# A change to a kernel

A Trainium2 kernel in raw Bass. Each change is traced through the code before it is run; then its result is given, and at the end why.

## The inputs

From the reference program:

~~~python
D_MODEL = 1024
BATCH = 1
SEQ = 512
DEPTH = 1
DEC_BATCH = 8
DEC_SEQ = 1
PAST_LEN = 4096
PAGE_SIZE = 128
MIX_WIDTH = D_MODEL
ATTN_WIDTH = MIX_WIDTH // 2
CONV_CH = MIX_WIDTH - ATTN_WIDTH
DIFF_HEADS = 4
V_DIM = ATTN_WIDTH // DIFF_HEADS
QK_DIM = V_DIM // 2
QK_COLS = DIFF_HEADS * 2 * QK_DIM
IN_COLS = 2 * QK_COLS + ATTN_WIDTH + 2 * CONV_CH
CONV_K = 31
ROPE_THETA = 10000.0
Q_BLOCK = 128
N_EXPERTS = 32
TOP_K = 4
D_FF = D_MODEL
SWIGLU_LIMIT = 7.0
SWIGLU_ALPHA = 1.702
EPS = 1e-6
NEG = -1e30
kernel_name = "hymba_conformer_diffattn_moe_step"
_drawn_inputs = setup_inputs
def setup_inputs(seed: int = 0) -> dict:
    key = jax.random.key(seed)
    it = iter(list(jax.random.split(key, 32)))
    f32 = jnp.float32
    def nrm(shape, scale):
        return scale * jax.random.normal(next(it), shape, f32)
    n_pages = PAST_LEN // PAGE_SIZE
    n_used = DEC_BATCH * n_pages
    n_phys = n_used + max(1, n_used // 4)
    x_prompt = nrm((BATCH, SEQ, D_MODEL), 1.0)
    x_sample = nrm((DEC_BATCH, DEC_SEQ, D_MODEL), 1.0)
    cache_k = nrm((DEPTH, n_phys, PAGE_SIZE, DIFF_HEADS, 2, QK_DIM), 1.0)
    cache_v = nrm((DEPTH, n_phys, PAGE_SIZE, DIFF_HEADS, V_DIM), 1.0)
    state_conv = nrm((DEPTH, DEC_BATCH, CONV_K - 1, CONV_CH), 0.5)
    page_table = jax.random.permutation(next(it), n_phys)[:n_used].reshape(DEC_BATCH, n_pages).astype(jnp.int32)
    return {
        "x_prompt": x_prompt,
        "x_sample": x_sample,
        "cache_k": cache_k,
        "cache_v": cache_v,
        "state_conv": state_conv,
        "page_table": page_table,
        "norm1_w": 1.0 + nrm((DEPTH, D_MODEL), 0.02),
        "w_in": nrm((DEPTH, D_MODEL, IN_COLS), D_MODEL ** -0.5),
        "q_norm_w": 1.0 + nrm((DEPTH, QK_DIM), 0.02),
        "k_norm_w": 1.0 + nrm((DEPTH, QK_DIM), 0.02),
        "lambda_q1": nrm((DEPTH, QK_DIM), 0.1),
        "lambda_k1": nrm((DEPTH, QK_DIM), 0.1),
        "lambda_q2": nrm((DEPTH, QK_DIM), 0.1),
        "lambda_k2": nrm((DEPTH, QK_DIM), 0.1),
        "subln_w": 1.0 + nrm((DEPTH, V_DIM), 0.02),
        "conv_w": nrm((DEPTH, CONV_K, CONV_CH), CONV_K ** -0.5),
        "conv_b": nrm((DEPTH, CONV_CH), 0.01),
        "conv_ln_g": 1.0 + nrm((DEPTH, CONV_CH), 0.02),
        "conv_ln_b": nrm((DEPTH, CONV_CH), 0.01),
        "w_out": nrm((DEPTH, MIX_WIDTH, D_MODEL), MIX_WIDTH ** -0.5),
        "norm2_w": 1.0 + nrm((DEPTH, D_MODEL), 0.02),
        "router_w": nrm((DEPTH, D_MODEL, N_EXPERTS), D_MODEL ** -0.5),
        "router_b": nrm((DEPTH, N_EXPERTS), 0.01),
        "w_gate_up": nrm((DEPTH, N_EXPERTS, D_MODEL, 2 * D_FF), D_MODEL ** -0.5),
        "b_gate_up": nrm((DEPTH, N_EXPERTS, 2 * D_FF), 0.01),
        "w_down": nrm((DEPTH, N_EXPERTS, D_FF, D_MODEL), D_FF ** -0.5),
        "b_down": nrm((DEPTH, N_EXPERTS, D_MODEL), 0.01),
    }
def setup_inputs(seed=0):
    import zlib
    import numpy as np
    out = dict(_drawn_inputs(seed))
    spreads = {}
    factors = {'b_gate_up': 8.0, 'b_down': 8.0}
    for name, (base, spread) in spreads.items():
        noise = np.random.default_rng([zlib.crc32(name.encode()), seed]).standard_normal(out[name].shape)
        drawn = base * np.exp(spread * noise) if base else spread * noise
        out[name] = jnp.asarray(drawn.astype(out[name].dtype))
    for name, factor in factors.items():
        out[name] = (out[name] * factor).astype(out[name].dtype)
    return out
~~~

## The kernel

This version passes the check below. Parts that the changes do not touch are left out, as marked.

~~~python
import math
import numpy as np
import concourse.bass as bass
from concourse import mybir
from contextlib import ExitStack
P = 128
D = 1024
KT = D // P
SEQ, NB = 512, 8
TOK = SEQ + NB
TILES = SEQ // P
H, C, QD, VD = 4, 2, 64, 128
HC = H * C
AW = H * VD
CH = 512
CT = CH // P
TAPS = 31
PAGES, PAGE = 32, 128
GP = 2
NG = PAGES // GP
RING = 4
VRING = 8
V_FEW = 32
LEAD = 4
IN_COLS = 2560
E, TOPK, F = 32, 4, 1024
PAIRS = TOK * TOPK
CAP = P
OVF = PAIRS // CAP
BLOCKS = E + OVF
TCOLS = BLOCKS + 2
KEPT = 2
UNUSED = 1 << 20
FIRST_KEY = float(1 << 16)
LIMIT, ALPHA = 7.0, 1.702
EPS = 1e-6
NEG = -1e30
SM_SCALE = QD ** -0.5
LAM_INIT = 0.8 - 0.6 * math.exp(0.0)
class Chain:
    def __init__(self, eng, sem, base=0):
        self.eng, self.sem, self.base, self.n = eng, sem, base, 0
    def link(self, ins):
        self.n += 1
        ins.then_inc(self.sem, 1)
        self.eng.wait_ge(self.sem, self.base + self.n)
def hybrid_step(nc, x_prompt, x_sample, cache_k, cache_v, state_conv, page_table, norm1_w, w_in,
# ... lines 48 to 53 left out
    ACT = mybir.ActivationFunctionType
    ALU = mybir.AluOpType
    X = mybir.AxisListType.X
    ctx = ExitStack()
    with ctx:
        def sb(name, shape, dt=fp32):
            return ctx.enter_context(nc.sbuf_tensor(name, shape, dt))
        def sem(name):
            return ctx.enter_context(nc.semaphore(name))
        SLOT = 4096
# ... lines 64 to 147 left out
        pair = ctx.enter_context(nc.psum_tensor("pair", [P, 1024], fp32))
        PS = [pair[:, 0:512], pair[:, 512:1024]] + [
            ctx.enter_context(nc.psum_tensor(f"bank{i}", [P, 512], fp32)) for i in range(2, 8)]
# ... lines 151 to 156 left out
        y_sb = k_T[:, 2:4, :].rearrange("p a n -> p (a n)")
# ... lines 158 to 205 left out
        TAIL = [1, 2, 3, 4, 0]
        UNITS = H * TILES
        ALL = 1 << 20
        SCHEDULE = []
        def plan(part, *weights, values=0, both=False):
            SCHEDULE.extend((part, w, w if both else values) for w in weights)
# ... lines 212 to 284 left out
        USES = {"P": {1: "TT", 2: "A", 4: "A", 6: "A", 8: "A", 10: "A", 12: "TT", 13: "T"}, "C": {0: "TTTT"},
# ... lines 286 to 299 left out
        def logits_bank(u):
            return U if u == TILES - 1 else M
        def rows_of(s):
            return NB if s == 0 else P
        def tail_no(s):
            return TAIL.index(s)
# ... lines 306 to 356 left out
        (counts_done, meta_out, bias_in, gathered, y_scattered, pair_done) = [sem(n) for n in (
             "counts_done", "meta_out", "bias_in", "gathered", "y_scattered",
             "pair_done")]
# ... lines 360 to 364 left out
        def after(eng, s, value):
            if isinstance(value, int) and value <= 0:
                return
            eng.wait_ge(s, value)
        def t_view(bank, n):
            return bank[:, :].rearrange("p (i n) -> p i n", n=P)[:, :, 0:n]
        def h_T_of(part):
            return h_T2 if part[0] == "P" and part[1] % 2 else h_T
        def first_sum(j):
            c0 = 20 + H * (j // H % 2) + j % H
            return stq[:, c0:c0 + 1]
        L_COLS = [(0, SEQ // 2), (SEQ // 2, SEQ // 2 + NB)]
# ... lines 377 to 379 left out
        def pieces(s, dst, k):
            if s:
                return [(dst, A[k % 2][:, :])]
            return [(dst[:, q * P:(q + 1) * P], A[k % 2][32 * q:32 * q + NB, 0:P]) for q in range(4)]
        def filled(full, k):
            return full[k % 2], k // 2 + 1
        V_START = 6
        V_OF_STEP = {V_START + g: (g - 1, g) if g % 2 else () for g in range(NG)}
        def groups_of(b, g):
            if g < V_START:
                b, g = b - 1, g + NG
            return [b * NG + gg for gg in V_OF_STEP[g]] if 0 <= b < NB else []
# ... lines 392 to 407 left out
        V_TAIL = NB * NG - RING
        def v_of(m):
            if m >= V_TAIL:
                return k_ring[:, m - V_TAIL]
            return (v_ring if m < V_FEW or m % VRING < RING else v_more)[:, m % RING]
        def v_loaded(m):
            if m >= V_TAIL:
                return k_full[m - V_TAIL], 16 * GP * (V_TAIL // RING + 2)
            if m < V_FEW:
                return v_full[m % RING], 16 * GP * (m // RING + 1)
            r, n = m % VRING, (m - V_FEW) // VRING + 1
            return v_full[r], 16 * GP * (n + (V_FEW // RING if r < RING else 0))
        def v_before(m):
            if m < V_FEW + RING:
                return m - RING
            return m - VRING if m >= V_FEW + VRING else -1
        FOLD, HALF = 4, SEQ // 2
        ROUNDS = (TAPS + 1) // FOLD
        COLS = HALF + FOLD - 1
        tap_w = w_slot[4].rearrange("p (c j n) -> p c j n", c=CT, j=ROUNDS)
        part_sums = [w_slot[3][:, n * 4 * COLS:(n + 1) * 4 * COLS].rearrange("p (r n) -> p r n", r=4) for n in range(2)]
        def conv_banks(half, ct):
            a_ks, t_ks = a_no[("V", half)][2 * ct:2 * ct + 2], t_no[("V", half)][2 * ct:2 * ct + 2]
            return [(A, a_full, a_free, k) for k in a_ks] + [(T, t_full, t_free, k) for k in t_ks]
        CHUNK_SLOT = [0, 3, 4, 5, 1, 2]
        gu_chunk = [w_slot[CHUNK_SLOT[c]].rearrange("p (k n) -> p k n", k=2) for c in range(4)]
        first_gu = gu_chunk[0:2] + [v_flat.rearrange("p (k n) -> p k n", k=2),
                                    mix[:, 0:SLOT].rearrange("p (k n) -> p k n", k=2)]
        OUT_ORDER = [TILES] + list(range(TILES))
        TERMS = len(OUT_ORDER) * TOPK
# ... lines 438 to 440 left out
        def _(sp):
# ... lines 442 to 449 left out
            def load_group(dst, done, cache, n):
                sp.load(page_regs, pages_sb[0:1, n * GP:(n + 1) * GP])
                for p in range(GP):
                    page = sp.snap(page_regs[p], min_val=0, max_val=cache.shape[0] - 1)
                    sp.dma_start(dst[:, p, :], cache[bass.ds(page, 1)].rearrange("a p n -> (a p) n")).then_inc(done, 16)
            def load_keys(n):
                after(sp, kred_done, n + 1 - RING)
                load_group(k_ring[:, n % RING], k_full[n % RING], kc, n)
            def load_values(m):
                if m == V_TAIL - VRING:
                    sp.wait_ge(kred_done, NB * NG)
                    for r in range(RING):
                        load_group(k_ring[:, r], k_full[r], vc, V_TAIL + r)
                if m < V_TAIL:
                    after(sp, pv_done, v_before(m) + 1)
                    load_group(v_of(m), v_loaded(m)[0], vc, m)
            def load_q(b):
                sp.dma_start(q_b[:, b % 2, :], q_rows[b].partition_broadcast(P)).then_inc(qb_in, 16)
            def key_step(b, g):
                n = b * NG + g
                if n + RING < NB * NG:
                    load_keys(n + RING)
                if g == NG - 1 and b + 2 < NB:
                    sp.wait_ge(kred_done, n + 1)
                    load_q(b + 2)
# ... lines 475 to 493 left out
            def part_p(s):
                yield
                if s == 1:
                    for m in range(RING):
                        load_values(m)
                yield from [None] * 4
                if s == TILES:
                    sp.wait_ge(*filled(a_full, a_no[("P", TILES)][0]))
                    for m in range(V_FEW + RING, V_FEW + VRING):
                        load_values(m)
            run_with_samples(key_step, value_step, {part: part_p(part[1]) if part[0] == "P" else iter(())
                                                    for part in a_no})
            def load_chunk(c, e, chunk=gu_chunk):
                if c < 4:
                    src = w_gate_up[0][bass.ds(e, 1), :, :].rearrange(
                        "a (p k) n -> (a p) k n", p=P)[:, 2 * c:2 * c + 2, :]
                    sp.dma_start(chunk[c], src).then_inc(w_full[c], 16)
                else:
                    q = c - 4
                    src = w_down[0][bass.ds(e, 1), q * 512:(q + 1) * 512, :].rearrange(
                        "a (p k) n -> (a p) k n", p=P)
                    sp.dma_start(dn_chunk[q], src).then_inc(w_full[c], 16)
            def load_gate_up(i, e):
                for c in range(4):
                    sp.wait_ge(w_used[c], i)
                    load_chunk(c, e)
            def load_down(i, e):
                for c in range(4, 6):
                    sp.wait_ge(w_used[c], i)
                    load_chunk(c, e)
# ... lines 524 to 529 left out
            load_chunk(3, e0)
            sp.wait_ge(bias_split, 1)
            load_chunk(2, e0)
            k, n = filled(a_full, a_no[("W", 0)][1])
            sp.wait_ge(k, n)
            for c in range(4, 6):
                load_chunk(c, e0)
            for c in range(2, 4):
                sp.wait_ge(w_full[c], 16)
                load_chunk(c, e1, first_gu)
            sp.wait_ge(gate_done, TILES + 1)
            sp.dma_start(slot_table[0:SEQ * TOPK, :].rearrange("(t p k) o -> p t (k o)", p=P, k=TOPK),
                         gates[:, 0:TILES, :].bitcast(i32)).then_inc(gates_out, 16)
            sp.dma_start(slot_table[SEQ * TOPK:PAIRS, :].rearrange("(p k) o -> p (k o)", k=TOPK),
                         gates[0:NB, TILES, :].bitcast(i32)).then_inc(gates_out, 16)
            def expert_at(i):
                return sp.value_load(e_tab[0:1, bass.ds(i, 1)], min_val=0, max_val=E - 1)
            for c in range(2):
                sp.wait_ge(w_used[c], 1)
# ... lines 549 to 569 left out
            with sp.Fori(0, OVF) as j:
                with sp.If(j < n):
# ... lines 572 to 575 left out
                    load_down(j + E, e)
            sp.wait_ge(y_cleared, 16 * KEPT)
            sp.wait_ge(y_scattered, (n + (E - KEPT)) * 16)
            for u in OUT_ORDER:
                r, m = row0[TAIL[u]], rows_of(TAIL[u])
                c, used = (3, E) if u == TILES else ((2, E), (3, E), (4, E - 1), (5, E - 1))[u]
                sp.wait_ge(w_used[c], used)
                sp.dma_start(out_rows[u][0:m, :],
                             y_rows[r * TOPK:(r + m) * TOPK, :].rearrange("(p k) n -> p (k n)", k=TOPK)
                             ).then_inc(y_loaded[u], 16)
            sp.wait_ge(x2_added, 16 * KEPT)
            for q in range(4, 6):
                sp.wait_ge(w_used[q], E)
# ... lines 589 to 594 left out
        def _(pool):
            V = Chain(pool, pool_step)
# ... lines 597 to 660 left out
            def column(i):
                return pool.value_load(col_tab[0:1, bass.ds(i, 1)], min_val=0, max_val=TCOLS - 1)
            def gather(i, first):
                if not first:
                    pool.wait_ge(xt_full, i * 2)
                pool.wait_ge(slots_done, 1)
                V.link(nc.gpsimd.tensor_copy(g_idx, slot_tok[:, bass.ds(column(i), 1)]))
                pool.reg_add(bound, rows_0, TOK - 1)
                pool.indirect_dma_start(xg[:, :], None, h2_rows[:, :], bass.IndirectOffsetOnAxis(g_idx, 0),
                                        bounds_check=bound, oob_is_err=False).then_inc(gathered, 16)
            def scatter(i, first, kept=0):
                pool.wait_ge(y_front, i + 1)
                pool.wait_ge(y_back, i + 1)
                if not first:
                    pool.wait_ge(y_scattered, (i - kept) * 16)
                V.link(nc.gpsimd.tensor_copy(y_idx, slots[:, bass.ds(column(i), 1)]))
                pool.reg_add(bound, rows_0, PAIRS - 1)
                pool.indirect_dma_start(y_rows[:, :], bass.IndirectOffsetOnAxis(y_idx, 0), y_sb, None,
                                        bounds_check=bound, oob_is_err=False).then_inc(y_scattered, 16)
            pool.wait_ge(exp_done, NB)
            V.link(nc.gpsimd.memset(zeros, 0.0))
            V.link(nc.gpsimd.memset(tail_gate, 0.0))
# ... lines 683 to 686 left out
            pool.wait_ge(meta_out, 2)
            for t in range(KEPT):
                V.link(nc.gpsimd.tensor_copy(tail_idx[:, t:t + 1], slots[:, bass.ds(column(E - KEPT + t), 1)]))
                V.link(nc.gpsimd.tensor_copy(tail_tok[:, t:t + 1], slot_tok[:, bass.ds(column(E - KEPT + t), 1)]))
            pool.reg_add(bound, rows_0, PAIRS - 1)
            for t in range(KEPT):
                pool.indirect_dma_start(y_rows[:, :], bass.IndirectOffsetOnAxis(tail_idx[:, t:t + 1], 0), zeros, None,
                                        bounds_check=bound, oob_is_err=False).then_inc(y_cleared, 16)
# ... lines 695 to 700 left out
            pool.reg_add(bound, rows_0, PAIRS - 1)
            for t in range(KEPT):
                pool.indirect_dma_start(tail_gate[:, t:t + 1].bitcast(i32), None, slot_table[:, :],
                                        bass.IndirectOffsetOnAxis(tail_idx[:, t:t + 1], 0),
# ... lines 705 to 708 left out
                gather(i + 2, False)
                scatter(i - 1, False)
            start += 2 * (E - 3)
            V.base, V.n = start, 0
            gather(E + 1, False)
            for i in range(E - 2, E - KEPT):
                scatter(i, False)
            def add_rows(t, src):
                pool.wait_ge(y_front, E - KEPT + t + 1)
                pool.wait_ge(y_back, E - KEPT + t + 1)
                after(pool, x2_added, 16 * t)
                pool.reg_add(bound, rows_0, TOK - 1)
                pool.indirect_dma_start(x2_rows[:, :], bass.IndirectOffsetOnAxis(tail_tok[:, t:t + 1], 0), src, None,
                                        bounds_check=bound, oob_is_err=False, compute_op=ALU.add
                                        ).then_inc(x2_added, 16)
            pool.wait_ge(x2_out, 16 * (TILES + 1))
            for t in range(KEPT):
                add_rows(t, y_last if t == KEPT - 1 else y_sb)
            start = V.base + V.n
            pool.wait_ge(meta_out, 3)
            n = pool.value_load(n_ovf[0:1, 0:1], min_val=0, max_val=OVF)
            with pool.Fori(0, OVF) as j:
                with pool.If(j < n):
                    V.base, V.n = j * 2 + start, 0
                    pool.wait_ge(x2_added, 16 * KEPT)
                    gather(j + (E + 2), False)
                    scatter(j + E, False, KEPT)
        @block.scalar
        def _(act):
            V = Chain(act, act_step)
# ... lines 739 to 743 left out
            def small(dst, src):
                n_in[0] += 16
                act.dma_start(dst, src).then_inc(setup_in, 16)
# ... lines 747 to 763 left out
            def rstd(out, tmp, ss, scale, signal):
                V.link(nc.scalar.activation(tmp, ss, ACT.Ln, bias=eps_c[0:ss.shape[0], :], scale=scale))
                nc.scalar.activation(out, tmp, ACT.Exp, scale=-0.5).then_inc(signal, 1)
            def normalise(src, n):
                V.link(nc.scalar.activation(h_tok[0:n, :], src[0:n, :], ACT.Square, accum_out=stn[0:n, 0:1]))
                rstd(stn[0:n, 2:3], stn[0:n, 1:2], stn[0:n, 0:1], 1.0 / D, rstd_done)
            def sigmoid_of_exp(e):
                V.link(nc.scalar.activation(e, e, ACT.Ln, bias=ones[0:e.shape[0], 0:1]))
                return nc.scalar.activation(e, e, ACT.Exp, scale=-1.0)
            def copy_t(k, dst, src, scale=1.0):
                act.wait_ge(*filled(t_full, k))
                nc.scalar.activation(dst, src, ACT.Copy, scale=scale).then_inc(t_free[k % 2], 1)
            def copy_h(part, n):
                for q, k in enumerate(t_no[part][0:2]):
                    copy_t(k, h_T_of(part)[:, 4 * q:4 * q + 4, 0:n], t_view(T[k % 2], n))
            def part_p(s):
# ... lines 780 to 784 left out
                act.wait_ge(rstd_done, s + 1)
                nc.scalar.activation(h_tok[0:n, :], x_in[0:n, :], ACT.Copy, scale=stn[0:n, 2:3]).then_inc(h_done, 1)
                yield
                act.wait_ge(h_done, s + 1)
# ... lines 789 to 796 left out
                for q, k in enumerate(t_k[0:2]):
                    act.wait_ge(*filled(t_full, k))
                    for kt in range(4 * q, 4 * q + 4):
                        ins = nc.scalar.activation(h_T_of(("P", s))[:, kt, 0:n], t_view(T[k % 2], n)[:, kt % 4, :],
                                                   ACT.Copy, scale=norm1_T[:, kt:kt + 1])
                    ins.then_inc(t_free[k % 2], 1)
                yield
                for c in range(5):
# ... lines 805 to 808 left out
                    if c < 2:
# ... lines 810 to 812 left out
                        for dst, src in pieces(s, qk[0:n, c * 512:(c + 1) * 512], k):
                            ins = nc.scalar.activation(dst, src, ACT.Copy)
                        ins.then_inc(a_free[k % 2], 1)
                        if c == 1:
# ... lines 817 to 825 left out
                    elif c == 2:
                        for dst, src in pieces(s, v_rows[s], k):
                            ins = nc.scalar.activation(dst, src, ACT.Copy)
                        ins.then_inc(a_free[k % 2], 1)
                        act.wait_ge(ss16_done, s + 2)
# ... lines 831 to 936 left out
            def load_x2(u):
                if u == TILES:
                    act.wait_ge(kred_done, NB * NG)
                elif u > 1:
                    act.wait_ge(x2_out, 16 * (u - 1))
                act.dma_start(x2_of[u][0:rows_of(TAIL[u]), :], x_rows[TAIL[u]]).then_inc(xw_loaded[u], 16)
# ... lines 943 to 967 left out
            def part_w(s):
# ... lines 969 to 976 left out
                for c in range(2):
                    yield
                    if s == 0:
                        k = a_no[("W", s)][c]
                        act.wait_ge(*filled(a_full, k))
                        for dst, src in pieces(s, qk[0:NB, c * 512:(c + 1) * 512], k):
                            ins = nc.scalar.activation(dst, src, ACT.Copy)
                        ins.then_inc(a_free[k % 2], 1)
                    yield
# ... lines 986 to 1017 left out
            def key_step(b, g):
                pass
            def value_step(b, g):
                if b < NB and g == 6:
                    act.wait_ge(sub_done, b + 1)
                    after(act, u_all, b)
                    after(act, es_done, b)
                    nc.scalar.activation(ex[:, :, :], sc[:, b % LEAD, :, :], ACT.Exp, scale=SM_SCALE
                                         ).then_inc(exp_done, 1)
                if 0 < b < NB and g == 7:
                    copy_u(b - 1)
            def copy_u(b):
                act.wait_ge(u_all, b + 1)
                after(act, ot_done, b)
                nc.scalar.activation(us[:, :], U[:, :], ACT.Copy).then_inc(us_done, 1)
            def part_b(_s):
                act.wait_ge(bias_in, 48)
                nc.scalar.activation(b_split[0:96, :], b_stage[0:96, :], ACT.Copy).then_inc(bias_hi, 1)
                yield
                act.wait_ge(bias_rest, 1)
                V.link(nc.scalar.activation(b_split[32:64, :], b_stage[32:64, :], ACT.Copy))
                nc.scalar.activation(b_split[64:96, :], b_stage[64:96, :], ACT.Copy).then_inc(bias_hi, 1)
                yield
                act.wait_ge(bias_rest, 2)
                nc.scalar.activation(b_split[64:96, :], b_stage[64:96, :], ACT.Copy).then_inc(bias_split, 1)
                yield
            def part_o(_s):
                copy_u(NB - 1)
                yield
                yield
                yield
                yield
                act.wait_ge(otsq_done, 1)
                rstd(sto[:, 0:32], sto[:, 32:64], S7[:, 288:320], 1.0 / VD, otr_done)
                yield
                yield
# ... lines 1054 to 1058 left out
            def act_block(i, before=None):
                copy_x(i + 1)
                for part in range(2):
                    act.wait_ge(gclip_done, i * 2 + (part + 1))
                    after(act, act_done, i * 2 + (part - 1))
                    nc.scalar.activation(s_act[part], g_act[part], ACT.Sigmoid, scale=ALPHA
                                         ).then_inc(sig_done, 1)
                for part in range(2):
                    act.wait_ge(at_full, i * 2 + (part + 1))
                    nc.scalar.activation(act_T[part], t_view(TB[part], P), ACT.Copy).then_inc(at_copied, 1)
                if before is not None:
                    copy_y(before, i == 1 if isinstance(i, int) else False)
            def copy_x(i):
                for q in range(2):
                    act.wait_ge(xt_full, i * 2 + (q + 1))
                    nc.scalar.activation(hg_T[:, 4 * q:4 * q + 4, :], t_view(TB[q], P), ACT.Copy
                                         ).then_inc(xt_copied, 1)
            def copy_last():
                act.wait_ge(w_used[5], E)
                act.wait_ge(late_slots_done, 1)
                for n in range(2):
                    m = nc.scalar.activation(y_last[0:64, 512 * n:512 * (n + 1)], PS[4][64 * n:64 * n + 64, :], ACT.Copy)
                m.then_inc(y_front, 1)
                for b in range(2):
                    for q in range(4):
                        m = nc.scalar.activation(y_last[64 + 32 * b:96 + 32 * b, 256 * q:256 * (q + 1)],
                                                 PS[5][32 * q:32 * q + 32, 256 * b:256 * (b + 1)], ACT.Copy)
                m.then_inc(y_back, 1)
            def copy_y(i, first, kept=0):
                act.wait_ge(w_used[5], i + 1)
                if not first:
                    act.wait_ge(y_scattered, (i - kept) * 16)
                for b in range(2):
                    for q in range(4):
                        m = nc.scalar.activation(y_sb[64 + 32 * b:96 + 32 * b, 256 * q:256 * (q + 1)],
                                                 PS[5][32 * q:32 * q + 32, 256 * b:256 * (b + 1)], ACT.Copy)
                m.then_inc(y_back, 1)
            TB = [PS[6], PS[7]]
            copy_x(0)
            act.wait_ge(x2_out, 16 * (TILES + 1))
            act_block(0)
            act_block(1, 0)
            with act.Fori(2, E) as i:
                act_block(i, i - 1)
            copy_last()
            act.wait_ge(meta_out, 3)
            n = act.value_load(n_ovf[0:1, 0:1], min_val=0, max_val=OVF)
            with act.Fori(0, OVF) as j:
                with act.If(j < n):
                    act_block(j + E)
                    act.wait_ge(x2_added, 16 * KEPT)
                    copy_y(j + E, False, KEPT)
            for s, n in ((k_out, TILES), (v_out, TILES), (u_out, 2), (state_out, 1)):
                act.wait_ge(s, 16 * n)
# ... lines 1113 to 1116 left out
        def _(pe):
            def fill_a(k):
                after(pe, a_free[k % 2], k // 2)
            def fill_t(k):
                after(pe, t_free[k % 2], k // 2)
            def transposes(k, src, n, count, cols=P):
                fill_t(k)
                for i in range(count):
                    m = pe.transpose(T[k % 2][0:cols, i * P:i * P + n], src[0:n, i * cols:(i + 1) * cols],
                                     ident[0:n, 0:n])
                m.then_inc(t_full[k % 2], 1)
            def transpose_h(part, n, done):
                pe.wait_ge(h_done, done)
                if part[0] == "P":
                    for q, k in enumerate(t_no[part][0:2]):
                        fill_t(k)
                        for i in range(4):
                            m = pe.transpose(T[k % 2][:, i * P:i * P + n], xg_by_k[0:n, 4 * q + i, :], ident[0:n, 0:n])
                        m.then_inc(t_full[k % 2], 1)
                    return
                for q, k in enumerate(t_no[part][0:2]):
                    transposes(k, h_tok[:, 4 * q * P:(4 * q + 4) * P], n, 4)
# ... lines 1139 to 1216 left out
            def part_n(s):
                yield from [None] * 4
                pe.wait_ge(on_done, s)
                transposes(t_no[("N", s)][0], o_tok, P, 4)
                yield
# ... lines 1222 to 1239 left out
            def fold(half, ct):
                n = CT * half + ct
                for bank, full, free, k in conv_banks(half, ct):
                    pe.wait_ge(free[k % 2], k // 2 + 1)
                after(pe, conv_done, n)
                for g in range(FOLD):
                    for r in range(4):
                        m = nc.tensor.matmul(M[32 * r:32 * r + 32, 0:HALF], ident[:, 32 * g:32 * g + 32],
                                             part_sums[n % 2][:, r, g:g + HALF], start=(g == 0), stop=(g == FOLD - 1))
                m.then_inc(fold_done, 1)
            def part_v(half):
                for u in range(CT + 1):
                    if u < CT:
                        taps(half, u)
                    if u:
                        fold(half, u - 1)
                    yield
# ... lines 1257 to 1299 left out
            def count_tokens():
                nc.tensor.matmul(M[:, E:2 * E], ones_b[:, :], chosen_sum, start=True, stop=False)
                nc.tensor.matmul(M[:, E:2 * E], ones_b[0:NB, :], chosen[0:NB, TILES, :], start=False, stop=True
                                 ).then_inc(counts_done, 1)
# ... lines 1304 to 1352 left out
            def part_b(_s):
                yield from [None] * 3
            def sample_out(b):
                pe.wait_ge(us_done, b + 1)
                for h in range(H):
                    m = nc.tensor.matmul(S7[:, 256 + 4 * b + h:257 + 4 * b + h], us[:, h * VD:(h + 1) * VD],
                                         coef[:, h:h + 1], start=True, stop=True)
                m.then_inc(ot_done, 1)
            def part_o(_s):
                yield
                sample_out(NB - 1)
                yield
                yield
                pe.wait_ge(otss_done, 1)
                nc.tensor.matmul(S7[:, 288:320], ones[:, :], ot_sq[:, :], start=True, stop=True).then_inc(otsq_done, 1)
                yield
                yield
                yield
            def key_step(b, g):
                pass
# ... lines 1373 to 1408 left out
            run_with_samples(key_step, value_step, stages)
            TB = [PS[6], PS[7]]
            def transpose_x(i):
                pe.wait_ge(gathered, i * 16 + 16)
                for q in range(2):
                    after(pe, at_copied, i * 2 + (q - 3))
                    for k in range(4):
                        m = pe.transpose(TB[q][:, k * P:(k + 1) * P], xg_by_k[:, 4 * q + k, :], ident[:, :])
                    m.then_inc(xt_full, 1)
            def gate_up_front(i, half, chunk=gu_chunk):
                def products(lhs, rhs, start, stop):
                    for part in range(2):
                        for half in range(2):
                            m = nc.tensor.matmul(PS[part][64 * half:64 * half + 64, :], lhs[:, 0:64],
                                                 rhs[:, part * F + half * 512:part * F + half * 512 + 512],
                                                 start=start, stop=stop)
                    return m
                for c in range(2 * half, 2 * half + 2):
                    pe.wait_ge(w_full[c], i * 16 + 16)
                    for k in range(2):
                        m = products(hg_T[:, 2 * c + k, :], chunk[c][:, k, :], c == 0 and k == 0, False)
                    m.then_inc(w_used[c], 1)
                if half:
                    pe.wait_ge(sel_done, i + 1)
                    products(sel[0:96, :], b_split[0:96, :], False, True).then_inc(gu_done, 1)
            def gate_up_back(i, b, half, chunk=gu_chunk):
                def products(lhs, rhs, start, stop):
                    for part in range(2):
                        for half in range(2):
                            p0 = 64 * part + 32 * half
                            nc.tensor.matmul(PS[2 + b][p0:p0 + 32, :], lhs[:, 64 + 32 * b:96 + 32 * b],
                                             rhs[:, part * F + half * 512:part * F + half * 512 + 512],
                                             start=start, stop=stop)
                for c in range(2 * half, 2 * half + 2):
                    pe.wait_ge(w_full[c], i * 16 + 16)
                    for k in range(2):
                        products(hg_T[:, 2 * c + k, :], chunk[c][:, k, :], c == 0 and k == 0, False)
                if half:
                    pe.wait_ge(sel_done, i + 1)
                    products(sel[0:96, :], b_split[0:96, :], False, True)
            def down_front(i, c, chunk=dn_chunk, full=w_full[4:6], loads=0):
                pe.wait_ge(full[c], i * 16 + 16 * (loads + 1))
                for k in range(4):
                    for n in range(2):
                        m = nc.tensor.matmul(PS[4][64 * n:64 * n + 64, :], act_T[0][:, k, 64 * c:64 * c + 64],
                                             chunk[c][:, k, n * 512:(n + 1) * 512],
                                             start=(c == 0 and k == 0), stop=(c == 1 and k == 3))
                        if c == 1 and k == 0 and n == 0:
                            m.then_inc(w_used[4], 1)
                if c == 1:
                    m.then_inc(w_used[5], 1)
            def down_back(i, b, chunks, chunk=dn_chunk, full=w_full[4:6], loads=0):
                for c in chunks:
                    pe.wait_ge(full[c], i * 16 + 16 * (loads + 1))
                    for k in range(4):
                        a0 = 64 * b + 32 * c
                        for q in range(4):
                            nc.tensor.matmul(PS[5][32 * q:32 * q + 32, 256 * b:256 * (b + 1)],
                                             act_T[1][:, k, a0:a0 + 32], chunk[c][:, k, q * 256:(q + 1) * 256],
                                             start=(c == 0 and k == 0), stop=(c == 1 and k == 3))
            def last_down_front(_i, c):
                down_front(0, c, last_dn, last_full)
            def last_down_back(_i, b, chunks):
                down_back(0, b, chunks, last_dn, last_full)
            def late_down_front(i, c):
                down_front(i, c, loads=-1)
            def late_down_back(i, b, chunks):
                down_back(i, b, chunks, loads=-1)
            def by_size(front, back, i, size=None):
                if size is None:
                    size = pe.value_load(n_tok[0:1, bass.ds(i, 1)], min_val=0, max_val=CAP)
                with pe.If(size > 64):
                    back(i, 0)
                    with pe.If(size > 96):
                        back(i, 1)
                front(i)
                return size
            def enter_late():
                pe.wait_ge(entry_done, TILES + 2)
                for u in range(TILES + 1):
                    n = rows_of(TAIL[u])
                    for k in range(TOPK):
                        col = u * TOPK + k
                        m = nc.tensor.matmul(PS[5][:, 0:2 * (TCOLS - E)], late_rank[col // 16][0:n, col % 16, :],
                                             late_id[0:n, col, :, :].rearrange("p h c -> p (h c)"),
                                             start=(col == 0), stop=(u == TILES and k == TOPK - 1))
                m.then_inc(slot_part, 1)
            def expert_block(i, before=None, chunk=gu_chunk, size=None):
                second = isinstance(i, int) and i == 1
                after(pe, gclip_done, 1 if second else i * 2)
                pe.wait_ge(xt_copied, i * 2 + 2)
                def back_products(i, b, half):
                    if second and half == 0 and b == 0:
                        pe.wait_ge(gclip_done, 2)
                    gate_up_back(i, b, half, chunk)
                for half in range(2):
                    size = by_size(lambda i: gate_up_front(i, half, chunk),
                                   lambda i, b: back_products(i, b, half), i, size)
                    if isinstance(i, int) and i == 1 and half == 0:
                        transpose_act(0)
                transpose_x(i + 1)
                if isinstance(i, int) and i == 0:
                    enter_late()
                if isinstance(i, int) and i == 1:
                    pe.wait_ge(late_slots_done, 1)
                if before is not None:
                    down_block(before, isinstance(i, int))
                if not (isinstance(i, int) and i == 0):
                    transpose_act(i)
                return size
            def transpose_act(i):
                for part in range(2):
                    pe.wait_ge(xt_copied, i * 2 + (part + 3))
                    pe.wait_ge(act_done, i * 2 + (part + 1))
                    for k in range(4):
                        m = pe.transpose(TB[part][:, k * P:(k + 1) * P],
                                         act_tok[part].rearrange("t (p k) -> t k p", k=4)[:, k, :], ident[:, :])
                    m.then_inc(at_full, 1)
            def down_block(i, first, front=down_front, back=down_back, size=None):
                pe.wait_ge(at_copied, i * 2 + 2)
                if not first:
                    pe.wait_ge(y_front, i)
                if size is None:
                    size = pe.value_load(n_tok[0:1, bass.ds(i, 1)], min_val=0, max_val=CAP)
                with pe.If(size > 64):
                    if not first:
                        pe.wait_ge(y_back, i)
                    back(i, 0, [0])
                front(i, 0)
                with pe.If(size > 64):
                    back(i, 0, [1])
                    with pe.If(size > 96):
                        back(i, 1, [0, 1])
                front(i, 1)
            def keep_busy(products):
                for n in range(products):
                    nc.tensor.matmul(U[:, 0:P], ident[:, :], ident[:, :], start=True, stop=True)
# ... lines 1546 to 1553 left out
            pe.wait_ge(bias_split, 1)
            expert_block(0, size=first_size)
            pe.wait_ge(meta_out, 2)
            expert_block(1, 0, first_gu)
# ... lines 1558 to 1562 left out
            with pe.Fori(0, OVF) as j:
                with pe.If(j < n):
                    size = expert_block(j + E)
                    down_block(j + E, False, late_down_front, late_down_back, size)
        @block.vector
        def _(dve):
            V = Chain(dve, dve_step)
            def add(out, a, b, op=ALU.add):
                return nc.vector.tensor_tensor(out, a, b, op)
            def mul(out, a, b):
                return nc.vector.tensor_tensor(out, a, b, ALU.mult)
            def total(out, src):
                return nc.vector.tensor_reduce(out, src, X, ALU.add)
# ... lines 1576 to 1591 left out
            def scale_rows(done, src, n):
                dve.wait_ge(rstd_done, done)
                nc.vector.scalar_tensor_tensor(h_tok[0:n, :], src[0:n, :], stn[0:n, 2:3], norm_b[0:n, :],
                                               ALU.mult, ALU.mult).then_inc(h_done, 1)
# ... lines 1596 to 1696 left out
            def part_v(half):
                yield from [None] * (CT + 1)
# ... lines 1699 to 1761 left out
            def place_experts():
                V.link(mul(ahead, c0[0:E, :], ident[0:E, 0:E]))
                V.link(total(col_n, ahead))
                V.link(nc.vector.scalar_tensor_tensor(key, c0[0:E, :], float(E), row_key, ALU.mult, ALU.add))
                V.link(nc.vector.scalar_tensor_tensor(key_e, col_n, float(E), col_key, ALU.mult, ALU.add))
                V.link(nc.vector.tensor_scalar(ahead, key, key_e, None, ALU.is_gt))
                V.link(total(rank_e, ahead))
                nc.vector.tensor_scalar(place, rank_at, rank_e, None, ALU.is_equal).then_inc(order_done, 1)
            def read_order():
                dve.wait_ge(counts_done, 2)
                V.link(nc.vector.tensor_copy(e_tab[:, 1:E], O[0:1, 1:E]))
                V.link(nc.vector.tensor_copy(col_tab[:, 1:E], O[0:1, 1:E]))
                nc.vector.tensor_scalar(n_tok[:, 1:E], O[0:1, E + 1:2 * E], float(CAP), None, ALU.min
                                        ).then_inc(meta_out, 1)
# ... lines 1776 to 1845 left out
            def key_step(b, g):
                r = g % RING
                if g == 0:
                    dve.wait_ge(qb_in, 32 if b == 0 else 16 * (b + 1))
                    after(dve, exp_done, b + 1 - LEAD)
                dve.wait_ge(k_full[r], 16 * GP * (4 * b + g // RING + 1))
                V.link(mul(k_ring[:, r, :, :], k_ring[:, r, :, :],
                           q_b[:, b % 2, :].unsqueeze(1).to_broadcast([P, GP, AW])))
                total(sc[:, b % LEAD, GP * g:GP * (g + 1), :],
                      k_ring[:, r, :, :].rearrange("p g (h d) -> p g h d", d=QD)).then_inc(kred_done, 1)
# ... lines 1856 to 1888 left out
            def part_b(_s):
                yield
                dve.wait_ge(bias_hi, 1)
                add(b_stage[0:96, :], b_stage[0:96, :], b_split[0:96, :], ALU.subtract).then_inc(bias_rest, 1)
                yield
                dve.wait_ge(bias_hi, 2)
                add(b_stage[64:96, :], b_stage[64:96, :], b_split[64:96, :], ALU.subtract).then_inc(bias_rest, 1)
                yield
# ... lines 1897 to 1915 left out
            STEPS = 7
            def select(i):
                e = dve.value_load(e_tab[0:1, bass.ds(i, 1)], min_val=0, max_val=E - 1)
                nc.vector.tensor_copy(sel[0:96, :], pick3[0:96, bass.ds(e, 1)].to_broadcast([96, P])
                                      ).then_inc(sel_done, 1)
# ... lines 1921 to 1951 left out
            def expert_block(i, before=None, kept=None):
                dve.wait_ge(gu_done, i + 1)
                sources = [[(g_act[0], u_act[0], PS[0][:, :], PS[1][:, :])],
                           [(g_act[1][64 * b:64 * b + 64, :], u_act[1][64 * b:64 * b + 64, :],
                             PS[2 + b][0:64, :], PS[2 + b][64:128, :]) for b in range(2)]]
                for part in range(2):
                    for g_out, u_out, g, u in sources[part]:
# ... lines 1959 to 1976 left out
                if before is not None:
                    copy_y(before, isinstance(before, int) and before == 0)
            def spread_gates():
                dve.wait_ge(slot_gates_in, 16 * KEPT)
                for t in range(KEPT):
                    for part, to, src, n in ((0, 0, 0, 64), (0, 64, 0, 64), (1, 0, 64, 32), (1, 32, 64, 32),
                                             (1, 64, 96, 32), (1, 96, 96, 32)):
                        V.link(nc.vector.tensor_copy(act_gate[to:to + n, 2 * t + part:2 * t + part + 1],
                                                     tail_gate[src:src + n, t:t + 1]))
            def copy_y(i, first, kept=0):
                dve.wait_ge(w_used[5], i + 1)
                if not first:
                    dve.wait_ge(y_scattered, (i - kept) * 16)
                V.link(nc.vector.tensor_copy(y_sb[0:64, 0:512], PS[4][0:64, :]))
                nc.vector.tensor_copy(y_sb[0:64, 512:], PS[4][64:128, :]).then_inc(y_front, 1)
            def enter_late():
                dve.wait_ge(x2_out, 16 * (TILES + 1))
                for a, ranks in enumerate(late_rank):
                    n = ranks.shape[1]
                    cols = slice(16 * a, 16 * a + n)
                    V.link(nc.vector.tensor_tensor(ranks, iota_r.unsqueeze(1).to_broadcast([P, n, CAP]),
                                                   ad[:, 2, cols].unsqueeze(2).to_broadcast([P, n, CAP]), ALU.is_equal))
                late_all = [P, (TILES + 1) * TOPK, TCOLS - E]
                in_late = big[:, :, 0:TCOLS - E]
                V.link(nc.vector.tensor_tensor(in_late, iota_o[:, :].unsqueeze(1).to_broadcast(late_all),
                                               ad[:, 0, :].unsqueeze(2).to_broadcast(late_all), ALU.is_equal))
                part = [id_part[:, half, :, :].rearrange("p t k -> p (t k)").unsqueeze(2).to_broadcast(late_all)
                        for half in range(2)]
                V.link(mul(late_id[:, :, 0, :], in_late, part[0]))
                mul(late_id[:, :, 1, :], in_late, part[1]).then_inc(entry_done, 1)
            def late_tables():
                dve.wait_ge(slot_part, TILES + 2)
                V.link(nc.vector.tensor_copy(late_sum, PS[5][:, 0:TCOLS - E]))
                V.link(add(late_sum, late_sum, PS[5][:, TCOLS - E:2 * (TCOLS - E)]))
                V.link(nc.vector.tensor_scalar(late_free, late_sum, 0.0, float(UNUSED), ALU.is_equal, ALU.mult))
                V.link(nc.vector.scalar_tensor_tensor(late_free, late_sum, -1.0, late_free, ALU.add, ALU.add))
                V.link(nc.vector.tensor_scalar(late_free, late_free, 0.0, float(UNUSED), ALU.max, ALU.min))
                V.link(nc.vector.tensor_copy(slots[:, E:], late_free))
                nc.vector.tensor_scalar(slot_tok[:, E:], slots[:, E:], 2, None, ALU.logical_shift_right
                                        ).then_inc(late_slots_done, 1)
# ... lines 2017 to 2021 left out
            V.base, V.n = start, 0
            with dve.Fori(2, E - KEPT) as i:
                V.base = (i - 2) * STEPS + start
                V.n = 0
                expert_block(i, i - 1)
                assert V.n == STEPS
            start += (E - KEPT - 2) * STEPS
            V.base, V.n = start, 0
            spread_gates()
            for t in range(KEPT):
                expert_block(E - KEPT + t, E - KEPT + t - 1, t)
            start = V.base + V.n
            n = dve.value_load(n_ovf[0:1, 0:1], min_val=0, max_val=OVF)
            with dve.Fori(0, OVF) as j:
                with dve.If(j < n):
                    V.base, V.n = j * STEPS + start, 0
                    expert_block(j + E)
                    dve.wait_ge(x2_added, 16 * KEPT)
                    copy_y(j + E, False, KEPT)
            terms = 0
            for u in OUT_ORDER:
# ... lines 2043 to 2058 left out
_INS = ["x_prompt", "x_sample", "cache_k", "cache_v", "state_conv", "page_table", "norm1_w", "w_in", "q_norm_w",
        "k_norm_w", "lambda_q1", "lambda_k1", "lambda_q2", "lambda_k2", "subln_w", "conv_w", "conv_b", "conv_ln_g",
        "conv_ln_b", "w_out", "norm2_w", "router_w", "router_b", "w_gate_up", "b_gate_up", "w_down", "b_down"]
_OUTS = [(1, 512, 1024), (8, 1, 1024), (1, 1, 512, 4, 2, 64), (1, 1, 512, 4, 128), (1, 1, 30, 512),
         (1, 8, 1, 4, 2, 64), (1, 8, 1, 4, 128), (1, 8, 30, 512)]
def _rope_table():
    half = QD // 2
    inv = np.power(np.float32(10000.0), -np.arange(half, dtype=np.float32) / np.float32(half)).astype(np.float32)
    pos = np.concatenate([np.arange(SEQ), np.full(NB, PAGES * PAGE)]).astype(np.float32)
    ang = (pos[:, None] * inv[None, :]).astype(np.float32)
    return np.stack([np.cos(ang), np.sin(ang)], axis=1).astype(np.float32)
def kernel(**inputs):
# ... lines 2071 to 2076 left out
    for name in _INS:
        a = _np.ascontiguousarray(inputs[name])
        arrays[f"in_{name}"] = a
        args.append(nc.dram_tensor(f"in_{name}", a.shape, _mybir.dt.from_np(a.dtype), kind="ExternalInput").ap())
# ... lines 2081 to 2083 left out
    args.append(nc.dram_tensor("rope_table", table.shape, fp32, kind="ExternalInput").ap())
    for i, shape in enumerate(_OUTS):
        args.append(nc.dram_tensor(f"out_{i}", shape, fp32, kind="ExternalOutput").ap())
    for name, shape, dt in (("h2_rows", (TOK, D), fp32), ("x2_rows", (TOK, D), fp32), ("y_rows", (PAIRS, D), fp32),
                            ("q_rows", (NB, AW), fp32), ("s_new_rows", (NB, HC), fp32),
                            ("slot_table", (P * TCOLS, 1), i32)):
        args.append(nc.dram_tensor(name, shape, dt, kind="Internal").ap())
# ... lines 2091 to 2094 left out
~~~

## The check

Each version is built for the chip and then run in the instruction-level simulator with its race detector on. The run must end, and the outputs must be finite and agree with the reference within bounds. A version can fail by a data race, a semaphore race, a deadlock, NaN or inf, wrong values, a read of memory that it has not written, or a refusal by the build. The simulator fills memory that was never written with NaN and refuses most reads of bytes that still belong to an earlier tile.

## Change 1, to the kernel above

~~~diff
--- before.py
+++ after.py
@@ -670,7 +670,7 @@
                                         bounds_check=bound, oob_is_err=False).then_inc(gathered, 16)
             def scatter(i, first, kept=0):
                 pool.wait_ge(y_front, i + 1)
-                pool.wait_ge(y_back, i + 1)
+                pool.wait_ge(y_back, i * 2 + 2)
                 if not first:
                     pool.wait_ge(y_scattered, (i - kept) * 16)
                 V.link(nc.gpsimd.tensor_copy(y_idx, slots[:, bass.ds(column(i), 1)]))
@@ -715,7 +715,7 @@
                 scatter(i, False)
             def add_rows(t, src):
                 pool.wait_ge(y_front, E - KEPT + t + 1)
-                pool.wait_ge(y_back, E - KEPT + t + 1)
+                pool.wait_ge(y_back, 2 * (E - KEPT + t + 1))
                 after(pool, x2_added, 16 * t)
                 pool.reg_add(bound, rows_0, TOK - 1)
                 pool.indirect_dma_start(x2_rows[:, :], bass.IndirectOffsetOnAxis(tail_tok[:, t:t + 1], 0), src, None,
@@ -1083,15 +1083,14 @@
                     for q in range(4):
                         m = nc.scalar.activation(y_last[64 + 32 * b:96 + 32 * b, 256 * q:256 * (q + 1)],
                                                  PS[5][32 * q:32 * q + 32, 256 * b:256 * (b + 1)], ACT.Copy)
-                m.then_inc(y_back, 1)
+                    m.then_inc(y_back, 1)
             def copy_y(i, first, kept=0):
                 act.wait_ge(w_used[5], i + 1)
                 if not first:
                     act.wait_ge(y_scattered, (i - kept) * 16)
-                for b in range(2):
-                    for q in range(4):
-                        m = nc.scalar.activation(y_sb[64 + 32 * b:96 + 32 * b, 256 * q:256 * (q + 1)],
-                                                 PS[5][32 * q:32 * q + 32, 256 * b:256 * (b + 1)], ACT.Copy)
+                for q in range(4):
+                    m = nc.scalar.activation(y_sb[64:96, 256 * q:256 * (q + 1)], PS[5][32 * q:32 * q + 32, 0:256],
+                                             ACT.Copy)
                 m.then_inc(y_back, 1)
             TB = [PS[6], PS[7]]
             copy_x(0)
@@ -1532,7 +1531,7 @@
                     size = pe.value_load(n_tok[0:1, bass.ds(i, 1)], min_val=0, max_val=CAP)
                 with pe.If(size > 64):
                     if not first:
-                        pe.wait_ge(y_back, i)
+                        pe.wait_ge(y_back, i * 2)
                     back(i, 0, [0])
                 front(i, 0)
                 with pe.If(size > 64):
@@ -1989,6 +1988,9 @@
                     dve.wait_ge(y_scattered, (i - kept) * 16)
                 V.link(nc.vector.tensor_copy(y_sb[0:64, 0:512], PS[4][0:64, :]))
                 nc.vector.tensor_copy(y_sb[0:64, 512:], PS[4][64:128, :]).then_inc(y_front, 1)
+                for q in range(4):
+                    m = nc.vector.tensor_copy(y_sb[96:128, 256 * q:256 * (q + 1)], PS[5][32 * q:32 * q + 32, 256:512])
+                m.then_inc(y_back, 1)
             def enter_late():
                 dve.wait_ge(x2_out, 16 * (TILES + 1))
                 for a, ranks in enumerate(late_rank):
~~~

### Trace

1. The hunks, in order.
- `scatter`: the `y_back` threshold goes from `i + 1` to `i * 2 + 2`.
- `add_rows`: the threshold becomes `2 * (E - KEPT + t + 1)`, which is 62 for t=0 and 64 for t=1.
- `copy_last` (scalar): `m.then_inc(y_back, 1)` moves inside `for b`, giving two increments. It reads PS[5] and writes `y_last[64:128]`.
- Scalar `copy_y`: only `y_sb[64:96]` from PS[5] columns 0:256, with one increment.
- PE `down_block`: the wait under `size > 64` becomes `i * 2`.
- Vector `copy_y`: four new copies PS[5] columns 256:512 -> `y_sb[96:128]`, one `y_back` increment on the last.

2. Does the new copy cover the old bytes? The removed b=1 pass wrote `y_sb[96:128, 256q:256(q+1)]` from `PS[5][32q:32q+32, 256:512]`. The vector loop names exactly those slices for q=0..3. Each is 32 partitions by 256 columns, at start partitions 0/32/64/96 in PSUM and 96 in SBUF. VectorE may read PSUM, and each instruction has one tensor input. Coverage and operands hold.

3. Do the waits cover the moved write? The vector function already has `dve.wait_ge(w_used[5], i + 1)` and, when not first, `dve.wait_ge(y_scattered, (i - kept) * 16)`. `down_front` increments `w_used[5]` on its last matmul, after the PE has issued `back`. TensorE matmuls complete in program order, so PS[5] is complete. The scatter wait protects the previous contents of `y_sb`. Both the RAW and WAR edges exist.

4. Does `assert V.n == STEPS` still hold? None of the four added copies uses `V.link`, so the chain count stays unchanged. They write disjoint columns and none reads another's result. The last one's increment follows its predecessors on the strict FIFO VectorE queue.

5. Totals of `y_back`. Block 0: scalar 1 + vector 1 = 2, and `scatter(0)` waits for 2. Block 1: total 4, wait 4. Block 15: total 32, wait 32. Block 30 through `copy_y`: total 62, and `add_rows(0)` waits for 62. `copy_last`: two more, total 64, and `add_rows(1)` waits for 64. An overflow block with j=0 adds two, total 66, and `scatter(32)` waits for 66. No threshold is unreachable.

6. Can one engine run ahead and supply the other's count in the ordinary blocks? Scalar `copy_y(1)` waits for `y_scattered >= 16`. That comes from `scatter(0)`, which needed `y_back >= 2`; at that point only one increment from each engine is possible. The same argument covers i=15: `copy_y(16)` needs 16*16 from scatters 0..15, and scatter 15 needs 32, so both sides of block 15 are finished. It holds up to `copy_y(30)`, which waits for 480, the thirty scatters 0..29. Through block 30 neither engine gets ahead.

7. Is the PE wait exact? Before `back(31)` it would need 62. Increments beyond 62 require `w_used[5] >= 32`, which this same PE block produces, so they cannot substitute for earlier ones there. When that branch runs, both readers are finished. The wait exists only inside `with pe.If(size > 64)`.

8. Now the tail, where step 6's guard is absent. `copy_last` waits only for `act.wait_ge(w_used[5], E)` and `late_slots_done`. It has no `y_scattered` wait, because it writes `y_last`. Is the vector engine's increment for block 30 ordered before its two increments?
- Vector `copy_y(30)` increments `y_front` after the PS[4] copies and before the four new PS[5] copies. Its `y_back` increment comes last.
- PE `down_block(31)` waits for `y_front >= 31`. That covers only the PS[4] part.
- The `y_back >= 62` wait on PE is skipped when block 31 has at most 64 tokens.

9. What size has block 31? `place_experts` uses `tensor_scalar(ahead, key, key_e, None, ALU.is_gt)` and totals it, so a rank is the number of larger keys, and block 31 likely gets one of the smallest counts. There are 2080 pairs over 32 experts, a mean of 65. The smallest of 32 random counts are below 64 in all likelihood. Pinning of the first two experts is left out, but it concerns the head of the order. The PE therefore skips its `y_back` wait in block 31.

10. Could another edge restore the order? `late_slots_done` is set early, from `late_tables`. `transpose_act(31)` waits for `act_done`; its increment is in left-out lines of the vector `expert_block`. The printed call `copy_y(before, ...)` comes at the end of that function, after the activation work, so the gate activation signal cannot cover it. `gclip_done` belongs to the same earlier work. The scalar engine's own order covers only its own copies. No printed edge joins vector `y_back` of block 30 to `copy_last`.

11. Counts at `add_rows(0)`: after block 29 the value is 60. Scalar `copy_y(30)` makes 61. The missing count may come from vector `copy_y(30)` or from `copy_last` with b=0. The other wait, `y_front >= 31`, is already met. Thus 62 can be reached while `y_sb[96:128]` is still being written, and the DMA would read it. In the version before, scalar alone produced `y_back`, so count 31 always meant block 30. The single `y_back` wait now admits different increments.

12. Is the usual timing harmless? Four vector PSUM copies take roughly 1.6 us, and the down products of block 31 probably take longer. The values are then probably right, but the increments stay unordered.

13. PS[5] is now read by both engines in each block that `copy_y` handles, behind the same `w_used[5]` wait. The Trainium skill's PSUM page says ScalarE and VectorE reads collide on one bank and quadrant when simultaneous. By the VectorE page's cycle table, scalar needs about 0.36 us per quadrant and reaches q=3 near 1.07 us. Vector first spends about 1.3 us on PS[4], then starts at q=0. The walk is staggered by quadrant, so overlap is possible but not forced. It is a real secondary hazard, present from block 0, and could be reported as a bank conflict.

14. Weighing: capacity, operands, coverage and totals hold, and no deadlock appears. The missing order at `add_rows(0)` holds in the small-last-block case on every schedule, whereas the bank overlap of reads depends on timing. The forecast is a semaphore race on `y_back` between vector `copy_y(30)` and scalar `copy_last`, with the PS[5] bank conflict as the main alternative.

Verdict before the run: it fails with a semaphore race (chance of passing: 13 in 100).

### Result

The version failed with a data race.

~~~text
PsumBankConflict: PSUM bank conflict (core 0): Activation READ(bank5) and the earlier DVE READ(bank5) both use PSUM bank 5, partitions 0-31, and nothing orders them: the earlier instruction is DVE instruction #717 and engine Activation is only synchronized with DVE instructions through #713.
Prior Instruction I-11051 : DVE TensorCopy out=[dt.float32@k_T_set+197632:[[2048, 32], [1, 256]]] in=[dt.float32@bank5_set+256:[[512, 32], [1, 256]]] 
Current Instruction I-5860 : ACT Activation wait:S[w_used5]>=1 out=[dt.float32@k_T_set+132096:[[2048, 32], [1, 256]]] in=[dt.float32@bank5_set:[[512, 32], [1, 256]], 0, 1, 0] func=ActivationFunctionType.Copy 
~~~

## Trying a fix

Step 13 found it: DVE #717 and Activation both read bank5, partitions 0-31, and Activation is synchronized only through #713. The repair must order the two readers of each block. Steps 8 to 11 show `copy_last` unordered too; it needs 62 before touching PS[5] or `y_back`.

~~~diff
--- before.py
+++ after.py
@@ -1077,4 +1077,5 @@
                 act.wait_ge(w_used[5], E)
                 act.wait_ge(late_slots_done, 1)
+                act.wait_ge(y_back, 2 * (E - 1))
                 for n in range(2):
                     m = nc.scalar.activation(y_last[0:64, 512 * n:512 * (n + 1)], PS[4][64 * n:64 * n + 64, :], ACT.Copy)
@@ -1989,4 +1990,5 @@
                 V.link(nc.vector.tensor_copy(y_sb[0:64, 0:512], PS[4][0:64, :]))
                 nc.vector.tensor_copy(y_sb[0:64, 512:], PS[4][64:128, :]).then_inc(y_front, 1)
+                dve.wait_ge(y_back, i * 2 + 1)
                 for q in range(4):
                     m = nc.vector.tensor_copy(y_sb[96:128, 256 * q:256 * (q + 1)], PS[5][32 * q:32 * q + 32, 256:512])
~~~

Each block now counts scalar to 2i+1, then vector to 2i+2. The next scalar copy waits for a scatter, or in `copy_last` for 62, so no increment can replace another. The new risk is a deadlock: vector waits for scalar at the end of `expert_block`. Scalar first needs `at_full`, which rests on `act_done`, likely raised before that call in left-out lines. Totals stay unchanged, so a pass is expected. Chance of passing: 84 in 100.

The patched version passed the check.

The pass confirms that the reported pair is now ordered; the patched version was not run on a chip. The vector wait cures the fault and keeps the split. It gives up overlap: vector reads of `PS[5]` start only after all four scalar copies, though an order per quadrant would do. The `copy_last` wait was not tested alone, so its need rests on the printed lines, on block 31 having at most 64 tokens, which step 9 only estimated, and on no left-out line ordering the two. The try's count leaves out two cases: both increments of block 31 come from `copy_last`, and the first overflow block's scalar copy is kept behind the earlier increments by `x2_added`, which needs both `add_rows` calls, and not by a scatter. The forecast guessed where `act_done` is raised.

## Why change 1 failed

The deciding rule is on the Trainium skill's PSUM page: two engines on one bank and 32-partition quadrant need an order, even for two reads of disjoint columns. A common wait on `w_used[5]` orders each reader after TensorE and neither after the other. Before the change, the scalar engine alone made these evacuation reads, so its own queue kept them apart.

The fault could show on a chip too. Overlapping ScalarE and VectorE reads raised `PSUM_COLLISION` and mostly returned wrong data, by the same page. Whether these two overlap in time was not run.

The trace in hindsight. Step 13 found the conflict, down to "present from block 0", then called it "secondary" because the walk is "staggered by quadrant". That stagger assumed both engines start `copy_y` together. It is also the wrong test, since the check asks for an ordering edge. Step 14 repeated the mistake with "depends on timing" and ranked a tail fault at block 30 above an unordered pair met at block 0. Step 9's "The PE therefore skips its `y_back` wait in block 31" was stated as a fact, but rests on an estimate of that block's size.

Step 3 asked about RAW and WAR edges only. Comparing the two readers after `w_used[5] >= 1` would have settled the forecast.

The second fault, `y_back >= 62` being met by one vector increment or one from `copy_last`, follows from the printed lines only if block 31 has at most 64 tokens and no left-out line orders the two, and no run reported it. In the patched version `copy_last` waits for 62 itself, so its two increments come after those that `add_rows(0)` counts.

To carry over. When two engines access the same PSUM bank and quadrant, reads included, look for an edge between the two accesses. A common wait on the matmul gives two readers none. Rank an unordered pair by the first block that contains it, not by estimated overlap.
